# A change to a kernel

A Trainium2 kernel in raw Bass. Each change is traced through the code before it is run; then its result is given, and at the end why.

## The inputs

From the reference program:

~~~python
D_MODEL = 1024
BATCH = 1
SEQ = 256
DEPTH = 2
GRID_W = 64
CTX_LEN = 256
N_EVEN = (DEPTH + 1) // 2
N_ODD = DEPTH // 2
DN_ALPHA = (2 * DEPTH) ** 0.25
DN_BETA = (8 * DEPTH) ** -0.25
LN_EPS = 1e-6
D_FF = 2816
HY_W = D_MODEL // 2
HY_ORDER = 2
HY_IN = (HY_ORDER + 1) * HY_W
HY_EMB = 33
HY_FO = 64
HY_TARGET = 1e-2
HY_FAST = 0.3
HY_SLOW = 1.5
RW_W = D_MODEL - HY_W
RW_N = 64
RW_H = RW_W // RW_N
RW_DECAY_LORA = 64
RW_A_LORA = 64
RW_GATE_LORA = 128
RW_GN_EPS = 64e-5
RW_IN = 3 * RW_W + 2 * RW_DECAY_LORA + 2 * RW_A_LORA + RW_GATE_LORA
EV_IN = HY_IN + RW_IN
GLA_H = 4
GLA_DK = D_MODEL // 2
GLA_DV = D_MODEL
GLA_HK = GLA_DK // GLA_H
GLA_HV = GLA_DV // GLA_H
GLA_GATE_LORA = 16
GLA_NORMALIZER = 16.0
GLA_CHUNK = 64
GLA_EPS = 1e-5
OD_IN = 2 * GLA_DK + 2 * GLA_DV + 2 * GLA_GATE_LORA
kernel_name = "hyena_rwkv7_gla_prefix_trunk"
~~~

The reference program's inputs, by name, type and shape:

~~~text
x: float32 [1, 256, 1024]
c: float32 [1, 1024]
ctx: float32 [1, 256, 1024]
c_ctx: float32 [1024]
ada_w: float32 [2, 1024, 9216]
ada_b: float32 [2, 9216]
ln_g: float32 [2, 3, 1024]
ln_b: float32 [2, 3, 1024]
ffn_wg: float32 [2, 2, 1024, 2816]
ffn_wu: float32 [2, 2, 1024, 2816]
ffn_wd: float32 [2, 2, 2816, 1024]
ev_w_in: float32 [1, 1024, 3456]
ev_w_out: float32 [1, 1024, 1024]
hy_conv_w: float32 [1, 3, 1536]
hy_conv_b: float32 [1, 1536]
hy_f_w1: float32 [1, 33, 64]
hy_f_b1: float32 [1, 64]
hy_f_freq1: float32 [1, 64]
hy_f_w2: float32 [1, 64, 64]
hy_f_b2: float32 [1, 64]
hy_f_freq2: float32 [1, 64]
hy_f_w3: float32 [1, 64, 2048]
hy_skip: float32 [1, 2, 512]
rw_mu: float32 [1, 1920]
rw_w0: float32 [1, 2, 512]
rw_w_up: float32 [1, 2, 64, 512]
rw_a0: float32 [1, 2, 512]
rw_a_up: float32 [1, 2, 64, 512]
rw_g_up: float32 [1, 128, 512]
rw_k_k: float32 [1, 512]
rw_k_a: float32 [1, 512]
rw_r_k: float32 [1, 8, 64]
rw_gn_g: float32 [1, 512]
rw_gn_b: float32 [1, 512]
od_w_in: float32 [1, 1024, 3104]
od_w_out: float32 [1, 1024, 1024]
gla_g_up: float32 [1, 2, 16, 512]
gla_g_b: float32 [1, 2, 512]
gla_norm_g: float32 [1, 256]
~~~

## The kernel

This version passes the check below. Parts that the changes do not touch are left out, as marked.

~~~python
import math
from contextlib import ExitStack
import numpy as np
import concourse.bass as bass
from concourse import mybir
F32 = mybir.dt.float32
F32R = mybir.dt.float32r
U8 = mybir.dt.uint8
ALU = mybir.AluOpType
ACT = mybir.ActivationFunctionType
P = 128
D = 1024
# ... lines 13 to 22 left out
HW = 512
CT = HW // P
ZT = 27
HY_EMB, HY_FO = 33, 64
GN_EPS = 64e-5
GLA_EPS = 1e-5
# ... lines 29 to 34 stand in the diff
EVEN_PIECES = [4] * 6 + [3]
ODD_PIECES = [4, 1, 4, 4, 4, 4, 4]
FA = 12
SLOT = 4096
SUBS = 3 * DEPTH
Z_RING = 6
# ... lines 41 to 48 left out
    at = 0
# ... lines 50 to 52 left out
    at = P
# ... lines 54 to 56 left out
    at = 2 * P
# ... lines 58 to 62 left out
C = 64
STEPS = NT // C
# ... lines 65 to 119 left out
def plan():
# ... lines 121 to 130 left out
    chunks, piece0, arrival, holder, slot_total = {}, {}, [], [], [0] * R
# ... lines 132 to 140 left out
def program(nc, A, K, out):
    chunks, piece0, arrival, holder = plan()
    with ExitStack() as ctx:
        def sb(name, n, dt=F32, parts=P):
            return ctx.enter_context(nc.sbuf_tensor(name, [parts, n], dt))
# ... lines 146 to 148 left out
        v_kept = nc.dram_tensor("v_kept", (NT, HW), F32).ap()
# ... lines 150 to 154 left out
        ident = sb("ident", P)
# ... lines 156 to 165 left out
        rec = sb("rec", 192)
        arena = sb("arena", ARENA)
# ... lines 168 to 176 left out
        big = arena[:, 26624:40448]
# ... lines 178 to 190 left out
        bank = [psum[:, b, :] for b in range(8)]
# ... lines 192 to 196 left out
        def S(name):
            if name not in sems:
                sems[name] = ctx.enter_context(nc.semaphore(name))
            return sems[name]
# ... lines 201 to 221 left out
            def step(self):
                self.n += 1
                return 1
# ... lines 225 to 261 left out
        sgw = [big[:, 0:2048], big[:, 2048:4096]]
# ... lines 263 to 265 left out
        state = arena[:, 42496:43008].rearrange("p (d c v) -> p d c v", d=2, c=CT)
# ... lines 267 to 281 left out
        def step_chunk(d, n):
            return n if d == 0 else n ^ 3
        def within(d, n):
            lo = C * (step_chunk(d, n) % 2)
# ... lines 286 to 290 left out
        def two_kinds(rows, first_, second):
            a_, b_ = first_[rows, 0:1], second[rows, 0:1]
            return bass.AP(tensor=a_.tensor, offset=a_.offset,
                           ap=[a_.ap[0], [b_.offset - a_.offset, 2], [1, C]])
        lane_n, lane_v, lane_p = h[:, 3072:3328], h[:, 3328:3584], h[:, 3584:4096]
        def square_rows(kept, first_, n):
            v_ = kept[first_ * SQUARE:(first_ + n) * SQUARE].rearrange("(q x) -> q x", q=n)
            return v_[:, 0:C * C].rearrange("q (s t) -> s q t", t=C)
        def square_blocks(kept, first_, n):
            v_ = kept[first_ * SQUARE:(first_ + n) * SQUARE].rearrange("(l x) -> l x", l=4 * n)
            return v_[:, 0:LANE * C].rearrange("l (r t) -> l r t", t=C)[:, :, 0:LANE]
        def pair_rows(first_, n):
            v_ = inverse_kept[first_ * PAIR:(first_ + n) * PAIR].rearrange("(q x) -> q x", q=n)
            return v_[:, 0:2 * C * C].rearrange("q (s t) -> s q t", t=2 * C)
        def pair_blocks(first_, n, k):
            v_ = inverse_kept[first_ * PAIR:(first_ + n) * PAIR].rearrange("(l x) -> l x", l=4 * n)
            return v_[:, 0:2 * LANE * C].rearrange("l (r t) -> l r t", t=2 * C)[:, :, k * C:k * C + LANE]
        def lane_block(ap, m, row, col, order):
# ... lines 309 to 311 left out
            return bass.AP(tensor=flat.tensor, offset=flat.offset,
# ... lines 313 to 318 left out
        state = by_tile(arena[:, 42496:43008])
# ... lines 320 to 322 left out
        vt = vt_home.rearrange("p (b c) -> p b c", b=4)
        decays = [[at.rearrange("p (c t) -> p c t", c=CT) for at in (arena[:, 12288:12800], arena[:, 12800:13312],
                                                                      arena[:, 13312:13824])],
                  [at.rearrange("p (c t) -> p c t", c=CT) for at in (arena[:, 13824:14336], tmp[:, 0:512], rs[:, 0:512])]]
        early_read = arena[:, 15360:15872].rearrange("p (c t) -> p c t", c=CT)
        def decay_homes(j, d):
# ... lines 329 to 337 stand in the diff
            lead = " ".join("abc"[:len(ap.shape) - 2])
            return ap.rearrange(f"p {lead} (g s m) -> p {lead} g s m", s=2, m=m)[(slice(None),) * (len(ap.shape)) + (which,)]
        gq = big[:, 0:1024].rearrange("p (c t) -> p c t", c=4)
        gk = big[:, 1024:3072].rearrange("p (c t) -> p c t", c=4)
        gvt = big[:, 3072:7168].rearrange("p (b c) -> p b c", b=4)
        gog = big[:, 7168:9216].rearrange("p (c t) -> p c t", c=8)
        ggd = big[0:32, 9216:9728]
        lga = [big[:, 9728:11776], big[:, 11776:13824]]
# ... lines 346 to 353 left out
        kot = [pair_of(big[:, 0:1024]), pair_of(lgb[1][:, 1024:2048])]
        kht = [pair_of(lgb[0][:, 0:1024]), pair_of(arena[:, 44032:45056])]
        pm = lga[1].rearrange("p (d b h t) -> p d b h t", d=2, b=2, h=4)
        go = big[:, 1024:3072].rearrange("p (c t) -> p c t", c=8)
# ... lines 358 to 366 left out
        o_out = big[:, 0:2048].rearrange("p (b q d) -> p b q d", b=2, q=2)
        out_rows = out[0].rearrange("(r c) (q d) -> r c q d", r=ROWS, q=2)
        def piece_at(phase, g, q):
            if phase == "odd_in" and q >= 4:
                return chunks[phase, g][1 + (q - 1) // 4 if q > 4 else 1], (q - 5) % 4 if q > 4 else 0
            return chunks[phase, g][q // 4], q % 4
# ... lines 373 to 386 left out
        def piece_shape(buf, src):
            if len(src.shape) == 2:
                return buf
            return buf.rearrange("p (k n) -> p k n", k=src.shape[1])
        XCHUNK = lambda d, n: n if d == 0 else 3 - n
# ... lines 392 to 433 left out
        def _(sp):
# ... lines 435 to 443 left out
            def load_up(phase, g, c0, c):
                l, i = g // 3, (g % 3) // 2
                n = chunks[phase, g][c]
                dst = slot(n).rearrange("p (a k f) -> p a k f", a=2, k=KT)
# ... lines 448 to 522 left out
            def load_values(n):
# ... lines 524 to 528 left out
                for d in range(2):
                    at = C * step_chunk(d, n)
                    src = v_kept[at:at + C, :].rearrange("t (c e v) -> t c e v", c=CT, e=2)
                    for e in range(2):
                        sp.dma_start(sav[n % 2][rows_of[1 - e], e, d], src[:, :, e, :]).then_inc(S(f"v_in{n % 2}"), 16)
# ... lines 534 to 546 left out
            def lanes_back(j):
# ... lines 548 to 553 left out
                for d in range(2):
                    for y in range(2):
                        first_ = 64 * y + 32 * d
# ... lines 557 to 559 left out
            def recurrence_moves():
                sp.wait_ge(S("h_ready"), 2 * KT)
                sp.dma_start(h_kept, h[:, :]).then_inc(S("h_moves"), 16)
                sp.wait_ge(S("zeroed"), 2)
# ... lines 564 to 597 left out
            def load_filter(name, dst, src):
                sp.dma_start(dst, src).then_inc(S(name), 16)
# ... lines 600 to 617 left out
            for g in range(SUBS):
                if g == 1:
# ... lines 620 to 624 left out
                    sp.wait_ge(S("s_mm"), STEPS)
                    sp.dma_start(h[:, :], h_kept).then_inc(S("h_moves"), 16)
                    sp.wait_ge(S("o_mm"), STEPS)
# ... lines 628 to 640 left out
        def _(act):
            def load(name, dst, src):
                act.dma_start(dst, src).then_inc(S(name), 16)
# ... lines 644 to 667 left out
            for b in range(4):
                src = A["ctx"] if b < 2 else A["x"]
# ... lines 670 to 680 left out
            for k in range(KT):
                act.wait_ge(S("tok_turned"), k + 1)
                act.activation(hv[:, k], bank[1 + k % TOK_RING], ACT.Copy).then_inc(S("h_ready"), 1)
            def ada_out(g):
                act.wait_ge(S("ada_used"), AN * (g + 1))
                act.activation(ada_rows(g), ada_bank(g)[:, 0:AC], ACT.Copy).then_inc(S("ada_row"), 1)
            def hi(phase, g, q):
                n, pc, src = piece_at(phase, g, q)[0], piece0[phase, g] + q, piece_src(phase, g, q)
# ... lines 689 to 693 left out
                act.activation(piece_shape(split_hi(pc), src), src, ACT.Copy).then_inc(S("hi_done"), 1)
# ... lines 695 to 698 left out
            def filter_out(o):
                act.wait_ge(S("filt_dft"), o + 1)
                b = FILT_BANK[o]
                for i, at in ((2, 2), (3, 3), (0, 0), (1, 1), (4, 0)):
                    act.activation(kf[:, o, i], bank[b[at]], ACT.Copy).then_inc(S("kf_done"), 1)
                act.wait_ge(S("kf_done"), 6 * o + 5)
                act.activation(kf[0:1, o, 4], bank[b[4]][0:1], ACT.Copy).then_inc(S("kf_done"), 1)
# ... lines 706 to 708 left out
            def u_round(g):
                T0 = 0 if g < 5 else SEG
                act.wait_ge(S("mods"), g + 1)
                for k in range(KT):
                    if g:
                        act.wait_ge(S("normed"), KT * (g - 1) + k + 1)
                    for dst in (uhs, us) if k == 0 else (us,):
                        for s_ in range(2) if g < 5 else (1,):
                            ins = act.activation(dst[:, k, s_], hs[:, k, s_], ACT.Identity,
                                                 scale=modv[:, 24 * (g % 3) + 8 + k, s_:s_ + 1],
                                                 bias=modv[:, 24 * (g % 3) + k, s_:s_ + 1])
                        ins.then_inc(S("u_hi" if dst is uhs else "u_full"), 1)
                    if k:
                        act.wait_ge(S("u_full"), KT * g + k + 1)
                        act.activation(uhv[:, k, T0:NT], uv[:, k, T0:NT], ACT.Copy).then_inc(S("u_hi"), 1)
            def h_affine(g):
                T0 = 0 if g < 4 else SEG
                for k in range(KT):
                    act.wait_ge(S("normed"), KT * g + k + 1)
                    act.activation(hv[:, k, T0:NT], hv[:, k, T0:NT], ACT.Identity, scale=col("ln_g", 8 * g + k),
                                   bias=col("ln_b", 8 * g + k)).then_inc(S("h_ready"), 1)
            def ffn_silu(g):
                f = FFN.index(g)
                TN = NT if g < 5 else SEG
# ... lines 733 to 753 left out
            def norm(g):
# ... lines 755 to 757 left out
                act.activation(uv[:, 5, 0:TN], stat_banks(g)[0][:, 0:TN], ACT.Copy).then_inc(S("first_out"), 1)
# ... lines 759 to 770 left out
                act.activation(rs[:, 0:TN], tmp[:, 0:TN], ACT.Ln, bias=eps[:, 0:1]).then_inc(S("rstd"), 1)
                act.wait_ge(S("rstd"), 2 * g + 1)
                act.activation(rstd_bank(g)[:, 0:TN], rs[:, 0:TN], ACT.Exp, scale=-0.5).then_inc(S("rstd"), 1)
            def out_hi(g, src, k, TN):
                act.activation(uhv[:, k, 0:TN], src[:, 0:TN], ACT.Copy).then_inc(S("u_hi"), 1)
            def even_mixer():
# ... lines 777 to 779 left out
                def turned(n):
                    if n == 0:
                        act.wait_ge(S("chunk_split"), chunks["even_in", 1][5] + 1)
                    act.wait_ge(S("hy_turned"), n + 1)
                    act.activation((vtok, x1tok)[n % 2][:, n // 2], bank[Z_RING + n % 2], ACT.Copy).then_inc(S("vtok"), 1)
                for i in range(ZT):
                    if i > ZT - KT:
                        turned(i - ZT + KT - 1)
                    if i == ZT - 1:
                        act.wait_ge(S("z_done"), 20)
                        for c in range(CT):
                            act.activation(sgw[0][:, c * NT:(c + 1) * NT], zk[:, c * NT:(c + 1) * NT], ACT.Square,
                                           scale=col("k_k", c)).then_inc(S("kk_sq"), 1)
# ... lines 793 to 795 left out
                    act.activation(bigt[:, i], bank[i % Z_RING], ACT.Identity, scale=cfv[:, i, 1:2], bias=cfv[:, i, 3:4])\
# ... lines 797 to 805 left out
                act.activation(kk_rs, kk_rs, ACT.Exp, scale=-0.5).then_inc(S("kk_norm"), 1)
                act.activation(bigt[:, 26], bigt[:, 26], ACT.Sigmoid).then_inc(S("lora_in"), 1)
                tile_of = lambda ap, c: ap[:, c * NT:(c + 1) * NT]
                for n in range(8):
# ... lines 810 to 812 left out
                    for d in range(2):
                        dst = tile_of(sgw[d] if n < 4 else a_first if d == 0 else aa[1], c)
                        act.wait_ge(S("lora_psum"), 2 * n + d + 1)
                        act.activation(dst, bank[PAIRS[n % 2][d]], ACT.Sigmoid, bias=col("w0" if n < 4 else "a0", 4 * d + c))\
                           .then_inc(S("lora_out"), 1)
                act.wait_ge(S("lora_out"), 16)
                for d in range(2):
                    for c in range(CT):
                        act.activation(tile_of(bonus if d else kd[0], c), tile_of(aa[1] if d else a_first, c), ACT.Identity,
                                       scale=col("k_a", c), bias=one_ka[:, c:c + 1]).then_inc(S("kd_f"), 1)
                def v_out(b):
                    act.wait_ge(S("v_turned"), b + 1)
                    act.activation(vt[:, b], bank[SPARE[b]], ACT.Copy).then_inc(S("vt"), 1)
                def decays_of(j, d):
                    if j:
                        act.wait_ge(S("slots_1"), 2 + 4 * (j - 1))
                        act.wait_ge(S("first_slots"), 6)
                    ch = chunk_of(d, j)
# ... lines 831 to 850 stand in the diff
                v_out(1)
                for c in range(CT):
                    act.wait_ge(S("bonus_k"), c + 1)
                    act.activation(tile_of(bonus, c), tile_of(bonus, c), ACT.Identity, scale=col("r_k", c))\
                       .then_inc(S("bonus_in"), 1)
                decays_of(1, 0)
# ... lines 857 to 862 stand in the diff
                act.wait_ge(S("first_slots"), 9)
                act.activation(aa[0], a_first, ACT.Copy).then_inc(S("rates"), 1)
                def z_out(n, lv):
                    m, at = 1 << lv, 2 * (PE_LEVELS * n + lv - LANE_LEVELS)
                    for d in range(2):
                        act.wait_ge(S("z_mm"), at // 2 + 1)
                        act.activation(blocks(zs[:, d], m, d),
                                       bank[Z_BANK[d]][:, d * P:(d + 1) * P].rearrange("p (c g m) -> p c g m", c=CT, m=m), ACT.Copy)\
                            .then_inc(S("zs"), 1)
                def right_side_out(n):
                    act.wait_ge(S("x_mm"), n + 1)
                    act.activation(tmp[:, 512:1024].rearrange("p (d x) -> p d x", d=2), x_home, ACT.Copy).then_inc(S("xs"), 1)
                def solution_out(n, e):
                    act.wait_ge(S("s_mm"), n + 1)
                    act.activation(sav[n % 2][rows_of[e], e].rearrange("p d c v -> p d (c v)"), x_home[rows_of[e]], ACT.Copy)\
                        .then_inc(S("sa_second"), 1)
                def keys_out(n):
                    for e, b in enumerate((2, 3)):
                        act.wait_ge(S("kt_mm"), 2 * n + e + 1)
                        act.activation(bkt[n % 2][:, e].rearrange("p d c k -> p (d c k)"), bank[b], ACT.Copy)\
                            .then_inc(S("bkt"), 1)
                def outputs_out(n):
                    act.wait_ge(S("o_mm"), n + 1)
                    for d in range(2):
                        ch = step_chunk(d, n)
                        act.activation(three(oacc)[:, :, ch * C:(ch + 1) * C],
                                       bank[7][:, d * SEG:(d + 1) * SEG].rearrange("p (c t) -> p c t", c=CT), ACT.Copy)\
# ... lines 890 to 892 left out
                act.wait_ge(S("zeroed"), 6)
# ... lines 894 to 897 left out
                for n in range(STEPS):
# ... lines 899 to 901 left out
                    if n + 1 < STEPS:
# ... lines 903 to 909 left out
                    if n + 1 < STEPS:
# ... lines 911 to 914 left out
                    if n + 2 < STEPS:
                        keys_out(n + 2)
                for c in range(CT):
                    act.wait_ge(S("lora_psum"), 16 + c + 1)
                    act.activation(gate[:, c * NT:(c + 1) * NT], bank[2 + c % 2], ACT.Copy)\
                       .then_inc(S("lora_out"), 1)
                act.wait_ge(S("o_mm"), STEPS)
# ... lines 922 to 928 left out
                for i in range(4):
                    act.wait_ge(S("gn_sums"), CT + i + 1)
                    act.activation(gn_rstd[:, i * NT:(i + 1) * NT], bank[4 + i], ACT.Ln, scale=1 / 64.0,
                                   bias=eps[:, 2:3]).then_inc(S("mix_ln"), 1)
                for i in range(4):
                    at = slice(i * NT, (i + 1) * NT)
                    act.wait_ge(S("mix_ln"), i + 1)
                    act.activation(gn_rstd[:, at], gn_rstd[:, at], ACT.Exp, scale=-0.5).then_inc(S("gn_rstd"), 1)
# ... lines 937 to 941 left out
            def odd_mixer():
                act.wait_ge(S("zeroed"), 8)
# ... lines 944 to 946 left out
                for i, (q, kind, j) in enumerate(OD_TILES):
# ... lines 948 to 966 left out
                    for d, at in enumerate(LG_EXP):
                        if (kind, j) == at:
                            act.wait_ge(S("z1_done"), i + 1)
                            act.activation(lga[d], lga[d], ACT.Exp, scale=-1.0).then_inc(S("lg_exp"), 1)
                    for d, at in enumerate(LG_LN):
                        if (kind, j) == at:
                            act.wait_ge(S("lg_exp"), d + 1)
                            act.activation(lga[d], lga[d], ACT.Ln, bias=eps[:, 3:4]).then_inc(S("lg_ln"), 1)
                    for d, at in enumerate(LG_FACTORS):
                        if (kind, j) == at:
# ... lines 977 to 982 left out
                            act.activation(fl(kh[d]), fl(kh[d]), ACT.Exp, scale=-sign / GLA_N).then_inc(S("lat_exp"), 1)
                for n, q in enumerate(TURNS):
                    act.wait_ge(S("ko_turned"), n + 1)
                    dst = kot[n // 2][:, n % 2] if n < 4 else kht[(n - 4) // 2][:, n % 2]
                    act.activation(dst, bank[q], ACT.Copy).then_inc(S("kot"), 1)
                for n in range(3):
                    act.wait_ge(S("gs_mm"), n + 2)
                    for c in range(4):
                        for d in range(2):
                            act.activation(gst[:, d, n + 1, c], bank[4 * (n % 2) + 2 * d + c // 2]
                                           [:, (c % 2) * HV:(c % 2 + 1) * HV], ACT.Identity,
                                           scale=gpair[:, d, c, n:n + 1]).then_inc(S("gkv"), 1)
# ... lines 995 to 1001 left out
                for i in range(2):
                    act.wait_ge(S("gn_sums"), 2 * CT + i + 1)
                    act.activation(grs[:, 2 * i:2 * i + 2].rearrange("p c t -> p (c t)"), bank[i], ACT.Ln,
                                   scale=1.0 / HV, bias=eps[:, 1:2]).then_inc(S("mix_ln"), 1)
                for i in range(2):
                    act.wait_ge(S("mix_ln"), 4 + i + 1)
                    r_ = grs[:, 2 * i:2 * i + 2].rearrange("p c t -> p (c t)")
                    act.activation(r_, r_, ACT.Exp, scale=-0.5).then_inc(S("go_rstd"), 1)
# ... lines 1010 to 1031 left out
            act.activation(o_out[:, 1, 1], bank[3], ACT.Copy).then_inc(S("rows_out"), 1)
# ... lines 1033 to 1036 left out
        def _(pe):
# ... lines 1038 to 1128 left out
            def ffn(g):
                f = FFN.index(g)
                T0, TN = (0, NT) if g < 5 else (SEG, SEG)
                for (up, down, t0, t1), ga, after in zip((("up_a", "down_a", 0, FA), ("up_b", "down_b", FA, FT)),
                                                         ADA_IN.get(g, (None, None)), ADA_AFTER):
                    for q in range(t1 - t0):
# ... lines 1135 to 1151 left out
                        if ga is not None and q in after:
                            if q == after[0]:
                                pe.wait_ge(S("sc_ready"), 1 + list(ADA_IN).index(g))
# ... lines 1155 to 1175 left out
                    steps = [(p, kt) for p in range(KT) for kt in range(t1 - last, t1)]
# ... lines 1177 to 1197 left out
            def norm(g):
                TN = NT if g < 4 else SEG
# ... lines 1200 to 1225 left out
            def even_mixer():
# ... lines 1227 to 1246 left out
                for i in range(4):
# ... lines 1248 to 1250 left out
                    mm(bank[4 + i], blk[:, :], sgw[0][:, i * NT:(i + 1) * NT], True, True).then_inc(S("kk_sum"), 1)
# ... lines 1252 to 1272 left out
                def back_turned(s):
# ... lines 1274 to 1277 left out
                    ins.then_inc(S("hy_i"), 1)
                def back(s):
# ... lines 1280 to 1282 left out
                    ins.then_inc(S("hy_i"), 1)
# ... lines 1284 to 1303 left out
                def strict(j):
# ... lines 1305 to 1308 left out
                    else:
                        pe.wait_ge(S("first_slots"), 4)
# ... lines 1311 to 1334 left out
                def both_kinds(n, d):
                    j, t = n // 2, within(d, n)
                    if d == 0:
                        if n:
                            pe.wait_ge(S("k_done"), 4 * n if n > 1 else 2)
                        pe.wait_ge(S("a_done"), min(STEPS, n + 2 + n % 2) if n >= 2 else 2)
                        pe.wait_ge(S("slots_1"), 2 + 4 * j)
                        if n == 0:
                            pe.wait_ge(S("hy_done"), 2)
                            pe.wait_ge(S("first_slots"), 6)
                    elif n == 0:
                        pe.wait_ge(S("first_slots"), 8)
# ... lines 1347 to 1354 left out
                def turn_keys(n):
# ... lines 1356 to 1358 left out
                    elif n >= 2:
                        pe.wait_ge(S("state_new"), n - 1)
# ... lines 1361 to 1368 left out
                def widen_z(n, lv):
                    m, tu = 1 << lv, tus[n % 3]
                    if lv == LANE_LEVELS:
# ... lines 1372 to 1374 left out
                        if n:
                            pe.wait_ge(S("state_new"), n)
                        else:
                            pe.wait_ge(S("zeroed"), 6)
# ... lines 1379 to 1411 left out
                def right_side_state(n):
                    j = n // 2
                    pe.wait_ge(S("state_new"), n)
# ... lines 1415 to 1433 left out
                def new_state(n):
                    pe.wait_ge(S("bkt"), 2 * min(n + 2, STEPS))
# ... lines 1436 to 1495 left out
                pe.wait_ge(S("o_add"), 2 * STEPS)
# ... lines 1497 to 1504 left out
            def odd_mixer():
# ... lines 1506 to 1556 left out
                for n in range(3):
# ... lines 1558 to 1563 left out
                    for c in range(4):
                        for d in range(2):
                            ch = XCHUNK(d, n)
# ... lines 1567 to 1579 left out
                for n in range(4):
                    for vt_ in range(8):
# ... lines 1582 to 1584 left out
                        for d in range(2):
                            ch = XCHUNK(d, n)
# ... lines 1587 to 1615 left out
        def _(ve):
            v = Count()
            for i, val in enumerate((LN_EPS / ALPHA ** 2, GLA_EPS, GN_EPS, 1.0)):
                ve.memset(eps[:, i:i + 1], val).then_inc(S("ve_steps"), v.step())
            ve.wait_ge(S("ve_steps"), v.n)
            def sine_argument(i):
# ... lines 1622 to 1627 left out
                ve.tensor_scalar(turns, pre, 1 / TWO_PI, MAGIC, ALU.mult, ALU.add).then_inc(S("ve_steps"), v.step())
                ve.wait_ge(S("ve_steps"), v.n)
                ve.tensor_scalar(turns, turns, MAGIC, None, ALU.subtract).then_inc(S("ve_steps"), v.step())
# ... lines 1631 to 1639 left out
                ve.tensor_copy(par[:, i * P:i * P + n], bank[0][:, i * P:i * P + n]).then_inc(S("ve_steps"), v.step())
# ... lines 1641 to 1645 left out
            ve.tensor_scalar(cfv[:, 12:27, 0], mu, 0.5, None, ALU.mult).then_inc(S("ve_steps"), v.step())
            ve.tensor_scalar(cfv[:, 12:27, 2], mu, 0.5, None, ALU.mult).then_inc(S("ve_steps"), v.step())
            ve.tensor_scalar(cfv[:, 12:27, 1], mu, -1.0, 1.0, ALU.mult, ALU.add).then_inc(S("ve_steps"), v.step())
# ... lines 1649 to 1651 left out
                ve.tensor_scalar(scale_b, scale_b, 1.0, None, ALU.add).then_inc(S("ve_steps"), v.step())
            ve.wait_ge(S("ve_steps"), v.n)
            ve.sem_inc(S("par_done"), 1)
            ve.sem_inc(S("pairs_free"), 1)
            ve.sem_inc(S("pairs_free"), 1)
# ... lines 1657 to 1659 left out
            def pad_silu():
# ... lines 1661 to 1664 left out
                ve.tensor_copy(sc2[:, :, 2 * AN - 1], sgc[:, 0:8]).then_inc(S("ve_steps"), v.step())
                ve.tensor_copy(sc2[:, :, 2 * AN - 2], sgc[:, 8:16]).then_inc(S("ve_steps"), v.step())
                ve.wait_ge(S("ve_steps"), v.n)
                ve.sem_inc(S("sc_ready"), 1)
            sine_argument(1)
            pad_silu()
            def modulation(g):
# ... lines 1672 to 1674 left out
                ve.tensor_tensor(m.rearrange("p (c t) s -> p c t s", c=AN),
                                 ada_bank(g)[:, AC:AC + 48].rearrange("p (t c s) -> p c t s", c=AN, s=2),
                                 par[:, at:at + 24].rearrange("p (c t) -> p c t", c=AN).unsqueeze(3)
                                 .to_broadcast([P, AN, 24 // AN, 2]), ALU.add).then_inc(S("mods_read"), 1)
# ... lines 1679 to 1684 left out
                    ve.tensor_tensor(m[:, 0:8], m[:, 0:8], shift_b, ALU.add).then_inc(S("ve_steps"), v.step())
# ... lines 1686 to 1690 left out
                ve.sem_inc(S("mods"), 1)
            for o in range(2):
# ... lines 1693 to 1698 left out
                ve.sem_inc(S("taps_read"), 1)
# ... lines 1700 to 1703 left out
                ve.tensor_tensor(tap_m[o], taps[o][:, 0], taps[o][:, 1], ALU.subtract).then_inc(S("ve_steps"), v.step())
# ... lines 1705 to 1708 left out
            def u_low(g, k):
# ... lines 1710 to 1712 left out
                ve.tensor_tensor(ulv[:, k, T0:NT], uv[:, k, T0:NT], uhf[:, k, T0:NT], ALU.subtract).then_inc(S("u_lo"), 1)
            def out_lo(g, src, k, TN):
                ve.wait_ge(S("u_hi"), U_BASE[g] + KT + k + 1)
                ve.tensor_tensor(ulv[:, k, 0:TN], src[:, 0:TN], uhf[:, k, 0:TN], ALU.subtract).then_inc(S("u_lo"), 1)
            def ffn_gate(g):
                f = FFN.index(g)
                TN = NT if g < 5 else SEG
# ... lines 1720 to 1747 left out
            def norm(g):
                T0, TN = (0, NT) if g < 4 else (SEG, SEG)
                first_, mean, mean_sq = (b[:, 0:TN] for b in stat_banks(g))
# ... lines 1751 to 1795 left out
                def centre(k):
                    ve.tensor_tensor(uv[:, k, T0:NT], hv[:, k, T0:NT], mean, ALU.subtract).then_inc(S("centred"), 1)
# ... lines 1798 to 1800 left out
                ve.tensor_tensor(pair[0], mean_sq, pair[0], ALU.subtract).then_inc(S("var"), 1)
# ... lines 1802 to 1821 left out
            def even_mixer():
# ... lines 1823 to 1839 left out
                def multiplied(o, s):
                    ve.wait_ge(S("hy_f"), 2 * o + s + 1)
                    if o == 0 and s == 0:
                        ve.wait_ge(S("vtok"), 8)
                    else:
                        ve.wait_ge(S("hy_mul"), 2 * o + s)
                    for i in range(2):
                        re, im = bank[4 * s + i], bank[4 * s + 2 + i]
                        kre, kim, kre2 = kf[:, o, i], kf[:, o, 2 + i], kf[:, o, 4 if i == 0 else i]
                        ve.tensor_tensor(ft[0], re, kre, ALU.mult).then_inc(S("ve_steps"), v.step())
                        ve.tensor_tensor(ft[1], im, kim, ALU.mult).then_inc(S("ve_steps"), v.step())
                        ve.wait_ge(S("ve_steps"), v.n)
                        ve.tensor_tensor(yf[:, s, i], ft[0], ft[1], ALU.subtract).then_inc(S("ve_steps"), v.step())
                        ve.wait_ge(S("ve_steps"), v.n)
                        ve.tensor_tensor(ft[0], re, kim, ALU.mult).then_inc(S("ve_steps"), v.step())
                        ve.tensor_tensor(im, im, kre2, ALU.mult).then_inc(S("ve_steps"), v.step())
                        ve.wait_ge(S("ve_steps"), v.n)
                        ins = ve.tensor_tensor(yf[:, s, 2 + i], ft[0], im, ALU.add)
                        if i == 0:
                            ins.then_inc(S("ve_steps"), v.step())
                            ve.wait_ge(S("ve_steps"), v.n)
                    ins.then_inc(S("hy_mul"), 1)
                def hyena_out(s):
                    ve.wait_ge(S("hy_i"), 2 + s + 1)
# ... lines 1864 to 1869 left out
                def rates(d, from_, to):
                    r = three(rate[d])[:, :, from_ * P:to * P]
                    ve.scalar_tensor_tensor(out=r, in0=r, scalar=-1.0, in1=three(kk)[:, :, from_ * P:to * P], op0=ALU.mult,
                                            op1=ALU.mult).then_inc(S("ve_steps"), v.step())
                for s in range(2):
                    multiplied(0, s)
                def first_order(s):
                    ve.wait_ge(S("hy_i"), s + 1)
                    for a in range(2):
                        ve.tensor_tensor(vtok[:, 2 * s + a], bank[4 * s + a], x1tok[:, 2 * s + a], ALU.mult)\
                            .then_inc(S("hy_y1"), 1)
                first_order(0)
                ve.wait_ge(S("kk_norm"), 2)
                ve.wait_ge(S("ve_steps"), v.n)
                for c in range(CT):
# ... lines 1885 to 1890 stand in the diff
                        if c == 0 and d == 0:
                            ve.wait_ge(S("zeroed"), 3)
                        at = slice(c * NT, (c + 1) * NT)
# ... lines 1894 to 1914 stand in the diff
                for d in range(2):
                    recv, read, key = decay_homes(0, d)
                    ch = chunk_of(d, 0)
                    ve.wait_ge(S("exped"), d + 2)
                    ve.tensor_tensor(ar0[0][:, d], chunk(kk, ch), recv, ALU.mult).then_inc(S("first_slots"), 1)
                    ve.tensor_tensor(bk0[0][:, d], chunk(rate[d], ch), key, ALU.mult).then_inc(S("first_slots"), 1)
                mask_of = maskc[:, M_STRICT:M_STRICT + 4].rearrange("p (d a) t -> p d a t", a=2)
                def take_strict(j):
                    ve.wait_ge(S("a_mm"), j + 1)
                    if j:
                        ve.wait_ge(S("n_kept"), 32 * j)
                    for d in range(2):
# ... lines 1927 to 1950 stand in the diff
                        ve.wait_ge(S("zeroed"), 7 if n == 2 else 5)
                    else:
                        ve.wait_ge(S("o_mm"), n - 2)
                    mk = mask_of[:, d].rearrange("p a t -> p (a t)").unsqueeze(1).to_broadcast([P, CT, P])
                    for e in range(2):
                        ve.copy_predicated(factors[n % 3][:, d, e].rearrange("p c a t -> p c (a t)"), mk,
                                           bank[factor_bank(n, d, e)].rearrange("p (c t) -> p c t", c=CT)).then_inc(S("k_done"), 1)
                def double(n, lv):
# ... lines 1959 to 1961 left out
                    mask = lambda k, which: blocks(maskc[:, k], m, which).unsqueeze(1).to_broadcast([P, CT, 32 // m, m])
                    for d in range(2):
                        um, tm = (up, lo) if d == 0 else (lo, up)
                        ve.wait_ge(S("d_mm"), at // 2 + 1)
                        if lv < LANE_LEVELS + PE_LEVELS - 1:
                            ve.copy_predicated(blocks(tu[:, 1 - d, d], m, d), mask(tm, d), compact(T_BANK[d], d)).then_inc(S("tu"), 1)
# ... lines 1968 to 1976 stand in the diff
                    for d in range(2):
                        ch = step_chunk(d, n)
                        dst = three(oacc)[:, :, ch * C:(ch + 1) * C]
                        ve.tensor_tensor(dst, dst, bank[7][:, d * SEG:(d + 1) * SEG].rearrange("p (c t) -> p c t", c=CT), ALU.add)\
                            .then_inc(S("o_add"), 1)
# ... lines 1982 to 2027 left out
                    ve.tensor_copy(lane_p[:, 0:256].rearrange("p (r c) -> p r c", c=LANE), turned(lane_v))\
                        .then_inc(S("lanes"), 1)
                def lanes(j):
                    lane_pairs(j)
                    lane_level(4)
# ... lines 2033 to 2038 stand in the diff
                for c in range(CT):
                    ve.tensor_tensor(tile_of(zv, c), bank[SPARE[c]], tile_of(zv, c), ALU.mult).then_inc(S("ve_steps"), v.step())
                ve.wait_ge(S("ve_steps"), v.n)
                ve.sem_inc(S("first_slots"), 1)
                for d in range(2):
                    rates(d, 2, 4)
                ve.wait_ge(S("ve_steps"), v.n)
                ve.sem_inc(S("first_slots"), 1)
# ... lines 2047 to 2049 left out
                take_strict(1)
# ... lines 2051 to 2053 left out
                for n in range(STEPS):
                    more, ahead = n + 1 < STEPS, n + 2 < STEPS
# ... lines 2056 to 2072 left out
                    if n in (0, 2):
                        take_strict(n // 2 + 2)
# ... lines 2075 to 2081 left out
                ve.wait_ge(S("o_add"), 2 * STEPS)
# ... lines 2083 to 2102 left out
            def odd_mixer():
# ... lines 2104 to 2112 left out
                for d in range(2):
                    ve.wait_ge(S("lg_ln"), d + 1)
                    ve.tensor_tensor(lgb[d], lgb[d], lga[d], ALU.subtract).then_inc(S("ve_steps"), v.step())
# ... lines 2116 to 2122 left out
                    if d == 0:
                        tot = gcs[0][:, :, SEG - 1].unsqueeze(2).to_broadcast([P, 4, SEG])
                        ve.tensor_tensor(kout[0], tot, gcs[0][:, :, 0:SEG], ALU.subtract).then_inc(S("ve_steps"), v.step())
# ... lines 2126 to 2137 left out
                    ve.sem_inc(S("lat_arg"), 1)
# ... lines 2139 to 2141 left out
                    ve.tensor_tensor(kout[d], kout[d], gk[:, :, 0:SEG], ALU.mult).then_inc(S("ve_steps"), v.step())
                    ve.tensor_tensor(kh[d], gk[:, :, SEG:NT], kh[d], ALU.mult).then_inc(S("ve_steps"), v.step())
# ... lines 2144 to 2150 left out
                ve.sem_inc(S("lat_arg"), 1)
# ... lines 2152 to 2156 left out
                ve.wait_ge(S("zeroed"), 9)
# ... lines 2158 to 2181 left out
                    ve.tensor_tensor(pair_(go), bank[4 + c], pair_(gog), ALU.mult).then_inc(S("ve_steps"), v.step())
# ... lines 2183 to 2207 left out
        def _(pool):
            def remainder(phase, g, q):
                pc, src = piece0[phase, g] + q, piece_src(phase, g, q)
                pool.wait_ge(S("hi_done"), pc + 1)
                pool.tensor_tensor(piece_shape(split_lo(pc), src), src, piece_shape(split_hi(pc).bitcast(F32), src),
                                   ALU.subtract).then_inc(S("lo_done"), 1)
                return pc
            def remainders(phase, g, sizes, q=0):
                for count in sizes:
# ... lines 2217 to 2220 left out
                    pool.sem_inc(S("chunk_split"), 1)
# ... lines 2222 to 2236 left out
            def recurrence_slots():
                p = Count()
                pool.wait_ge(S("h_moves"), 16)
                pool.memset(h[:, 0:1024], 0.0).then_inc(S("zeroed"), 1)
                pool.memset(lane_v, 0.0).then_inc(S("pool_steps"), p.step())
                pool.wait_ge(S("pool_steps"), p.n)
                pool.memset(lane_v[:, 0:LANE * LANE:LANE + 1], 1.0).then_inc(S("zeroed"), 1)
# ... lines 2244 to 2246 left out
                pool.memset(scan_reset[:, 0:NT:C], 0.0).then_inc(S("zeroed"), 1)
# ... lines 2248 to 2250 left out
                pool.memset(strict_home, 0.0).then_inc(S("zeroed"), 1)
# ... lines 2252 to 2268 left out
                def reads(j):
                    for d in (1, 0):
                        pool.wait_ge(S("exped"), 2 * j + 3)
# ... lines 2272 to 2274 left out
                def receives(j):
                    for d in range(2):
                        pool.wait_ge(S("exped"), 2 * j + d + 2)
                        recv, read, key = decay_homes(j, d)
                        pool.tensor_tensor(ar0[j % 3][:, d], part(kk, d, j), recv, ALU.mult).then_inc(S("slots_0"), 1)
                        rated = a_first if d == 0 and j == 1 else aa[d]
                        pool.tensor_tensor(bk0[j % 2][:, d], part(rated, d, j), key, ALU.mult).then_inc(S("slots_0"), 1)
                reads(0)
# ... lines 2283 to 2291 stand in the diff
                for j in range(1, 4):
                    if j == 2:
                        pool.wait_ge(S("v_moves"), 16)
                        pool.wait_ge(S("hy_f"), 4)
                    elif j == 3:
# ... lines 2297 to 2308 left out
            for g in range(SUBS):
# ... lines 2310 to 2312 left out
                pool.sem_inc(S("chunk_split"), 1)
# ... lines 2314 to 2317 left out
                elif g == 4:
                    pool.memset(arena[0:32, 40448:41472], 0.0).then_inc(S("zeroed"), 1)
                    remainders("odd_in", g, ODD_PIECES[1:], 4)
                    pool.wait_ge(S("lat_arg"), 2)
                    pool.memset(lga[1], 0.0).then_inc(S("zeroed"), 1)
# ... lines 2323 to 2335 left out
def kernel(**inputs):
# ... lines 2337 to 2340 left out
    for name, value in inputs.items():
        arr = np.ascontiguousarray(value)
        arrays["in_" + name] = arr
        A[name] = nc.dram_tensor("in_" + name, arr.shape, mybir.dt.from_np(arr.dtype), kind="ExternalInput").ap()
    for name, arr in constants().items():
        arrays[name] = arr
        K[name] = nc.dram_tensor(name, arr.shape, mybir.dt.from_np(arr.dtype), kind="ExternalInput").ap()
# ... lines 2348 to 2351 left out
~~~

## The check

Each version is built for the chip and then run in the instruction-level simulator with its race detector on. The run must end, and the outputs must be finite and agree with the reference within bounds. A version can fail by a data race, a semaphore race, a deadlock, NaN or inf, wrong values, a read of memory that it has not written, or a refusal by the build. The simulator fills memory that was never written with NaN and refuses most reads of bytes that still belong to an earlier tile.

## Change 1, to the kernel above

~~~diff
--- before.py
+++ after.py
@@ -29,6 +29,7 @@
 GLA_N = 16.0
 HK, HV = 128, 256
 DECAY = math.exp(-0.5)
+CENTRE = 32 * DECAY
 R = 2
 PIECE = 1024
 PIECES = 4
@@ -329,9 +330,13 @@
             recv, read, key = decays[d]
             return recv, early_read if d and j < 2 else read, key
         scan_reset = arena[:, 10240:10752]
-        half = rec[:, 0:64].rearrange("p (d c n) -> p d c n", d=2, c=CT)
-        edec = rec[:, 64:128].rearrange("p (d c n) -> p d c n", d=2, c=CT)
-        carry = rec[:, 128:184].rearrange("p (n d c) -> p n d c", n=STEPS - 1, d=2)
+        centre = [rec[:, i:i + 1] for i in range(2)]
+        chunk_decay = rec[:, 64:128]
+        def carry(n):
+            at = [64 + CT * STEPS * d + step_chunk(d, n) for d in range(2)]
+            first_ = rec[:, at[0]:at[0] + 1]
+            return bass.AP(tensor=first_.tensor, offset=first_.offset,
+                           ap=[first_.ap[0], [at[1] - at[0], 2], [STEPS, CT], [0, C]])
         g_up_late = zk[:, 0:512]
         w_out_first = big[:, 4096:4096 + SLOT]
         def blocks(ap, m, which):
@@ -831,20 +836,25 @@
                     cs = three(sgw[d])[:, :, ch * P:(ch + 1) * P]
                     pieces = lambda ap: ap.rearrange("p c (n t) -> p c n t", n=2)
                     before = pieces(cs)[:, :, :, 0:C - 1]
-                    hf_ = half[:, d, :, 2 * ch:2 * ch + 2].unsqueeze(3)
                     recv, read, key = decay_homes(j, d)
                     later, head = (lambda ap: pieces(ap)[:, :, :, 1:C]), (lambda ap: pieces(ap)[:, :, :, 0:1])
+                    at_head = lambda i: centre[i].unsqueeze(1).unsqueeze(3).to_broadcast([P, CT, 2, 1])
+                    falls, rises = (-DECAY, centre[0]), (DECAY, centre[1])
                     if d == 0:
-                        steps = [(later(recv), before, -DECAY), (head(recv), hf_, DECAY), (key, cs, DECAY), (read, cs, -DECAY)]
+                        steps = [(later(recv), before, falls)] + [(head(recv), at_head(0), None)] * (j == 0) +\
+                                [(key, cs, rises), (read, cs, falls)]
                     else:
-                        steps = [(recv, cs, DECAY), (later(key), before, -DECAY), (head(key), hf_, DECAY),
-                                 (later(read), before, DECAY), (head(read), hf_, -DECAY)]
-                    for i, (dst, src, scale) in enumerate(steps):
-                        ins = act.activation(dst, src, ACT.Exp, scale=scale)
+                        steps = [(recv, cs, rises), (later(key), before, falls)] + [(head(key), at_head(0), None)] * (j == 0) +\
+                                [(later(read), before, rises)] + [(head(read), at_head(1), None)] * (j % 2 == 0)
+                    for i, (dst, src, by) in enumerate(steps):
+                        if by is None:
+                            ins = act.activation(dst, src, ACT.Exp)
+                        else:
+                            ins = act.activation(dst, src, ACT.Exp, scale=by[0], bias=by[1])
                     ins.then_inc(S("exped"), 1)
                 act.wait_ge(S("sums"), 1)
                 act.wait_ge(S("kk_ready"), 4)
-                act.activation(rec[:, 64:128], rec[:, 0:64], ACT.Exp, scale=-DECAY).then_inc(S("exped"), 1)
+                act.activation(chunk_decay, big[:, 0:4096].rearrange("p (x t) -> p x t", t=C)[:, :, C - 1], ACT.Exp, scale=-DECAY).then_inc(S("exped"), 1)
                 decays_of(0, 0)
                 decays_of(0, 1)
                 v_out(0)
@@ -857,6 +867,9 @@
                 decays_of(1, 1)
                 v_out(2)
                 v_out(3)
+                act.wait_ge(S("hy_i"), 4)
+                for zeros in (arena[:, 4096:8192], arena[:, 45056:45568]):
+                    act.activation(zeros, ident[:, 0:1].to_broadcast(list(zeros.shape)), ACT.Copy, scale=0.0).then_inc(S("zeroed"), 1)
                 act.wait_ge(S("vt"), 4)
                 act.dma_start(v_kept.rearrange("(b p) n -> p b n", p=P), vt).then_inc(S("v_moves"), 16)
                 act.wait_ge(S("hy_done"), 4)
@@ -1885,6 +1898,8 @@
                     ve.scalar_tensor_tensor(out=tile_of(kk, c), in0=tile_of(zk, c), scalar=neg_kk[:, c:c + 1],
                                             in1=tile_of(kk_rs, c), op0=ALU.mult, op1=ALU.mult).then_inc(S("kk_ready"), 1)
                 first_order(1)
+                for i, val in enumerate((CENTRE, -CENTRE)):
+                    ve.memset(centre[i], val).then_inc(S("ve_steps"), v.step())
                 for c in range(CT):
                     for d in range(2):
                         ve.wait_ge(S("lora_out"), 2 * c + d + 1)
@@ -1894,21 +1909,12 @@
                         ve.tensor_tensor_scan(sgw[d][:, at], scan_reset, sgw[d][:, at], 0.0, ALU.mult, ALU.add)\
                             .then_inc(S("ve_steps"), v.step())
                 ve.wait_ge(S("ve_steps"), v.n)
-                for d in range(2):
-                    ve.tensor_scalar(half[:, d], sgw[d].rearrange("p (c n t) -> p c n t", c=CT, n=STEPS)[:, :, :, C - 1],
-                                     0.5, None, ALU.mult).then_inc(S("ve_steps"), v.step())
-                ve.wait_ge(S("ve_steps"), v.n)
-                for d in range(2):
-                    chunks = sgw[d].rearrange("p (g t) -> p g t", t=C)
-                    hb = rec[:, 32 * d:32 * d + 32].unsqueeze(2).to_broadcast([P, 32, C])
-                    ve.tensor_tensor(chunks, chunks, hb, ALU.subtract).then_inc(S("ve_steps"), v.step())
-                ve.wait_ge(S("ve_steps"), v.n)
                 ve.sem_inc(S("sums"), 1)
+                multiplied(1, 0)
                 ve.wait_ge(S("kk_ready"), 4)
                 ve.wait_ge(S("kd_f"), 8)
                 for d in range(2):
                     rates(d, chunk_of(d, 0), chunk_of(d, 0) + 1)
-                multiplied(1, 0)
                 ve.wait_ge(S("ve_steps"), v.n)
                 chunk = lambda ap, ch: three(ap)[:, :, ch * P:(ch + 1) * P]
                 ve.wait_ge(S("h_moves"), 144)
@@ -1927,24 +1933,15 @@
                         ve.copy_predicated(strict_home[:, d * 512:(d + 1) * 512].rearrange("p (x t) -> p x t", t=C),
                                            maskc[:, M_STRICT].unsqueeze(1).to_broadcast([P, 2 * CT, C]),
                                            bank[d].rearrange("p (x t) -> p x t", t=C)).then_inc(S("a_done"), 1)
+                ve.wait_ge(S("zeroed"), 4)
+                take_strict(0)
                 ve.wait_ge(S("bonus_k"), 1)
                 for d in range(2):
                     ve.tensor_tensor(bk1[:, d], chunk(kd[d], chunk_of(d, 0)), decay_homes(0, d)[2], ALU.mult)\
                         .then_inc(S("first_slots"), 1)
-                ve.wait_ge(S("zeroed"), 4)
-                take_strict(0)
                 multiplied(1, 1)
                 hyena_out(0)
-                rates(0, 1, 2)
-                rates(1, 0, 1)
-                ve.wait_ge(S("ve_steps"), v.n)
-                ve.sem_inc(S("first_slots"), 1)
                 ve.wait_ge(S("exped"), 1)
-                for n in range(STEPS - 1):
-                    for d in range(2):
-                        ve.tensor_tensor(carry[:, n, d], edec[:, d, :, step_chunk(d, n)], edec[:, d, :, step_chunk(d, n + 1)],
-                                         ALU.mult).then_inc(S("ve_steps"), v.step())
-                ve.wait_ge(S("ve_steps"), v.n)
                 def take_factors(n, d):
                     ve.wait_ge(S("k_mm"), 2 * n + d + 1)
                     if n < 3:
@@ -1968,9 +1965,7 @@
                         ve.copy_predicated(blocks(tu[:, d, d], m, 1 - d), mask(um, 1 - d), compact(4, d)).then_inc(S("tu"), 1)
                 def take_state(n):
                     ve.wait_ge(S("ns_mm"), n + 1)
-                    scale = carry[:, n].rearrange("p d c -> p (d c)").unsqueeze(2).to_broadcast([P, 2 * CT, C])
-                    ve.tensor_tensor(state.rearrange("p d c v -> p (d c) v"), bank[4].rearrange("p (g v) -> p g v", v=C), scale,
-                                     ALU.mult).then_inc(S("state_new"), 1)
+                    ve.tensor_tensor(state, bank[4].rearrange("p (d c v) -> p d c v", d=2, v=C), carry(n), ALU.mult).then_inc(S("state_new"), 1)
                 def take_outputs(n):
                     ve.wait_ge(S("o_mm"), n + 1)
                     ve.wait_ge(S("o_add"), 2 * n)
@@ -2033,6 +2028,10 @@
                     lane_level(8)
                     lanes_out()
                 lanes(0)
+                rates(0, 1, 2)
+                rates(1, 0, 1)
+                ve.wait_ge(S("ve_steps"), v.n)
+                ve.sem_inc(S("first_slots"), 1)
                 hyena_out(1)
                 ve.wait_ge(S("bonus_sum"), 4)
                 ve.wait_ge(S("v_turned"), 4)
@@ -2283,9 +2282,6 @@
                 pool.wait_ge(S("h_moves"), 144)
                 pool.wait_ge(S("first_slots"), 7)
                 receives(1)
-                pool.wait_ge(S("hy_i"), 4)
-                pool.memset(arena[:, 4096:8192], 0.0).then_inc(S("zeroed"), 1)
-                pool.memset(arena[:, 45056:45568], 0.0).then_inc(S("zeroed"), 1)
                 pool.wait_ge(S("rates"), 1)
                 pool.wait_ge(S("slots_0"), 4)
                 pool.memset(arena[:, 2048:4096], 0.0).then_inc(S("zeroed"), 1)
~~~

### Trace

1. Hunks in order.
 - Constant `CENTRE = 32 * DECAY`.
 - `half`, `edec` and the `carry` table go. In come `centre` (rec columns 0 and 1), `chunk_decay` (rec 64:128) and `carry(n)`, a hand-built pattern.
 - `decays_of`: scale plus bias, heads written only for some j.
 - The first `exped` activation now reads chunk totals from `big`.
 - ACT takes over two zero fills (arena 4096:8192 and 45056:45568, `zeroed`).
 - VE gains two memsets of `centre`.
 - VE drops the halving and subtraction, and `multiplied(1, 0)` moves up.
 - `take_strict(0)` moves before `bk1`; `rates(0,1,2)`/`rates(1,0,1)` and their `first_slots` increment move after `lanes(0)`; the carry products go.
 - `take_state` uses `carry(n)`.
 - Pool loses the two memsets.

2. Layout of `chunk_decay`. `big[:, 0:4096]` is `sgw[0]` then `sgw[1]`, viewed as 64 groups of 64. With NT = 512, C = 64, STEPS = 8 and CT = 4, group x = 32d + 8c + chunk, and column 63 is the chunk total. rec[64 + x] = exp(-DECAY*total). `carry(n)` addresses 64 + 32d + step_chunk(d, n) with CT step 8, value step 0. For n = 0 the columns are 64 and 99, difference 35. For n = 3 they are 67 and 96, difference 29. For n = 6 they are 70 and 101, difference 31. Shape [128, 2, 4, 64] equals `state` and the bank view. All inside rec. The operand is legal: one PSUM input and one SBUF input.

3. Who writes `centre` before ACT reads it? The memsets count in `ve_steps`; VE waits on `v.n` after the scans and then raises `sums`, which ACT awaits. The same wait covers the scan totals. VE then waits `exped` >= 1 before any `take_state`. Closed.

4. Exponent algebra within one chunk, writing k = DECAY. For d = 0: `recv` = exp(-k(before - 32)), head exp(CENTRE); `key` = exp(k(cs - 32)); `read` = exp(-k(cs - 32)). For d = 1: `recv` = exp(k(cs - 32)); `key` = exp(-k(before - 32)), head exp(CENTRE); `read` = exp(k(before - 32)), head exp(-CENTRE). The products recv*key and read*key lose the 32, as they lost `half`. The largest factor is exp(19.4), about 2.7e8, so no overflow in fp32.

5. Are heads kept where they are skipped? `recv` and `key` homes are the same for all j, so the j = 0 head stays in place. d = 1 `read` is `early_read` for j = 0, 1 and tmp for j = 2, 3; the head is written at j = 0 and j = 2. `right_side_out` writes tmp 512:1024, clear of tmp 0:512. Other writers of tmp 0:512 or rs within the mixer are not in the printed lines. The printed ones keep the heads.

6. State between chunks, d = 0. The sum in bank 4 is over k*exp(k(cs - 32)). The true end state is exp(-k(total_n - 32)) times it. The next chunk's head `recv` is exp(CENTRE), so the stored state must be the true one times exp(-CENTRE). The carry is exp(-k*total_n): chunk n's own total. `carry(n)` supplies step_chunk(0, n). Right.

7. State between chunks, d = 1. Both scans run forwards in time, since `tensor_tensor_scan` has no reversal and `before` is columns 0:63 for both directions. The backward pass finishes chunk n at position 0, whose `key` is exp(CENTRE); the true end state is therefore exp(-CENTRE) times the bank sum, with no total in it. The next backward chunk starts at position 63, whose `recv` is exp(k(total' - 32)), total' being that next chunk's total. For the incoming state to count once, the stored state must be true * exp(-k(total' - 32)). The carry is exp(-k*total'), which belongs to step_chunk(1, n + 1).

8. Does `carry(n)` give that? It takes `step_chunk(d, n)` for both d. At n = 0, d = 1 it reads chunk 3's decay, where chunk 2's is needed. At n = 3 it reads chunk 0's, where chunk 7's is needed. At n = 6 it reads chunk 5's, where chunk 4's is needed. The old product `edec[n] * edec[n + 1]` was symmetric: half of each chunk, right for both directions. With a fixed centre the symmetry is gone. Every backward state handed over is off by exp(-k(total_n - total_{n+1})), per channel.

9. Is that factor small enough to vanish? Totals are sums of 64 data-dependent sigmoids with k = 0.61, so a difference of 1 gives a factor of 1.8 or 0.55. The incoming state counts in full at position 63, because `recv` undoes the common decay; a tiny carry does not hide the ratio. The inputs' spread is not printed, so the size is likely rather than proved. All values stay finite.

10. The moved zero fills. Could `zeroed` be met by the wrong increments? ACT waits `hy_i` >= 4, which follows `multiplied(1, 1)` on VE, and that follows VE's `zeroed` >= 4. So Pool's four come first. Pool's arena 2048:4096 memset waits on `rates`, which ACT raises after its fills; the Trainium skill's PSUM page calls the ScalarE queue strict FIFO. The numbering 5, 6, 7 stands. The value is ident times 0.0, and ident is finite. Pool's former wait on `first_slots` 7 also put the fill after `hyena_out(0)`; whether that reads arena 4096:8192 is left out. `hyena_out(1)` already ran beside the old memset with only `hy_i` 4 in common.

11. Cycles from the moves? `take_strict(0)` needs `a_mm` 1, and PE's `strict(0)` needs `first_slots` 4, raised before it. `bk1` gives 5 and 6, which ACT's `decays_of(1, 0)` and PE await. The increment to 7 now follows `lanes(0)`; the printed waiter is Pool's `receives(1)`, and 8 still follows 7. `multiplied(1, 0)` needs `hy_f` 3, fed by both `first_order` calls, and `sums` is already raised, so ACT proceeds. No cycle in the printed lines.

12. Weighing. The backward carry takes the wrong chunk on every schedule. The possible overlap of ACT's fill with `hyena_out(0)` rests on unseen lines and ranks below it. The forecast is finite but wrong output; the remaining chance of passing is that chunk totals barely differ on the drawn inputs.

Verdict before the run: it gives wrong values (chance of passing: 13 in 100).

### Result

The version was refused by the build.

~~~text
AssertionError: Valid range for Ln on the Scalar Engine is [-1.8446744073709552e19, 1.8446744073709552e19], got 2.375388e19
~~~

## Trying a fix

Step 8 found it: for d = 1 `carry(n)` reads chunk n's total instead of chunk n + 1's. The mis-scaled backward state likely compounds through the outputs until an `Ln` argument, likely the group norm's, reaches 2.375388e19, beyond the message's 1.8446744073709552e19 limit.

~~~diff
--- before.py
+++ after.py
@@ -334,5 +334,5 @@
         chunk_decay = rec[:, 64:128]
         def carry(n):
-            at = [64 + CT * STEPS * d + step_chunk(d, n) for d in range(2)]
+            at = [64 + CT * STEPS * d + step_chunk(d, n + d) for d in range(2)]
             first_ = rec[:, at[0]:at[0] + 1]
             return bass.AP(tensor=first_.tensor, offset=first_.offset,
~~~

Forward keeps `step_chunk(0, n)`; backward now takes `step_chunk(1, n + 1)`, the decay that its next chunk's `recv` undoes. At n = 0, 3 and 6 the columns are 64 and 98, 67 and 103, 70 and 100, all inside `chunk_decay`. No wait or count changes. The remaining risk is a skipped head overwritten by a left-out line, or a race around the moved fills, which the range error may have hidden. Chance of passing: 83 in 100.

The patched version passed the check.

The run confirms that changing `step_chunk(d, n)` to `step_chunk(d, n + d)` is enough for the check; the patched version was not run on a chip. It cures the fault and gives up no part of the change and no overlap. The run does not show which `Ln` was met or how the error grew: both were guesses that rest partly on left-out lines. No run tested the moved fills or skipped heads alone. The printed lines show no other place to mend.

## Why change 1 failed

The rule comes from the code: a carry holds the decay that the key side left out of the finished chunk's sum and the decay that the next `recv` assumes. With a fixed centre, the first needs the finished chunk's total for d = 0, and the second needs the next chunk's for d = 1. Before the change, `edec[n] * edec[n + 1]` supplied half of each total, which was right in both directions.

On a chip. The backward carry would take the wrong chunk there too. The build refuses this version, so no program exists and nothing reaches a chip.

The trace in hindsight. Steps 7 and 8 reached the real fault, and their chunk numbers recount correctly. The class went wrong from step 9 on: it tried a difference of 1 and never bounded the difference. Sigmoids summed over 64 positions allow one of nearly 64, hence a factor of up to about exp(38.8), or 7e16, at a single handover. The printed even mixer later feeds group sums to `ACT.Ln` with `scale=1 / 64.0`, so an oversized state had a range-limited function in its likely path. "All values stay finite" did not settle the class, since a range check on Ln can stop a finite value before any comparison with the reference.

Step 12 left a chance that totals "barely differ" on the drawn inputs; the runs rule that out, since this one index separates the refused version from the one that passed. The possible overlap of the ACT fill with `hyena_out(0)`, raised in step 10, is equally present in the patched version, so it was not this failure.

To carry over. When a symmetric rescaling of a chunked recurrence is replaced by a fixed centre, derive the carry for each direction separately. Then bound a wrong carry by the largest possible total and follow it to the next range-limited function such as Ln.
